# A change to a kernel

A Trainium2 kernel in raw Bass. Each change is traced through the code before it is run; then its result is given, and at the end why.

## The inputs

From the reference program:

~~~python
D_MODEL = 1024
BATCH = 1
SEQ = 512
DEPTH = 2
N_MIXERS = 2
HEAD_DIM = 128
N_MAIN_HEADS = 12
N_MEM_HEADS = 4
N_MEM = 256
INNER = (N_MAIN_HEADS + N_MEM_HEADS) * HEAD_DIM
MAIN_W = N_MAIN_HEADS * HEAD_DIM
MEM_W = N_MEM_HEADS * HEAD_DIM
RET_KEY_DIM = HEAD_DIM // 2
BLOCK_Q = 128
RET_CHUNK = 128
ROPE_BASE = 10000.0
EPS = 1e-6
NEG = -1e30
FOX_IN = 3 * MAIN_W + N_MAIN_HEADS + MEM_W + INNER
RET_IN = 2 * N_MAIN_HEADS * RET_KEY_DIM + MAIN_W + MEM_W + INNER
N_FOX = len(range(0, DEPTH, N_MIXERS))
N_RET = len(range(1, DEPTH, N_MIXERS))
DEPTH_2 = 1
DILATED_PATTERNS = ((128, 1), (512, 4), (2048, 16))
N_GROUPS = len(DILATED_PATTERNS)
HEADS_PER_GROUP = 4
N_HEADS_A = N_GROUPS * HEADS_PER_GROUP
QKV_WIDTH = N_HEADS_A * HEAD_DIM
ATTN_OUT = HEADS_PER_GROUP * HEAD_DIM
CONV_DIM = D_MODEL
CONV_WIDTH = 31
D_FF = 2816
FFN_CONV_WIDTH = 3
N_BUCKETS = 32
MAX_DISTANCE = 2048
IN_WIDTH = 3 * QKV_WIDTH + 2 * CONV_DIM + 2 * D_MODEL
RMS_EPS = 1e-6
LN_EPS = 1e-5
def setup_inputs(seed=0):
    out = dict(first_inputs(seed))
    for name, value in second_inputs(seed + 1).items():
        if name != "x":
            out[name + "_2"] = value
    return out
def setup_inputs(seed=0):
    import zlib
    import numpy as np
    out = dict(_drawn_inputs(seed))
    spreads = {}
    factors = {'mem_norm_g': 8.0, 'b_gate_2': 8.0, 'conv_ln_b_2': 3.381, 'ffn_conv_b_2': 3.38}
    for name, (base, spread) in spreads.items():
        noise = np.random.default_rng([zlib.crc32(name.encode()), seed]).standard_normal(out[name].shape)
        drawn = base * np.exp(spread * noise) if base else spread * noise
        out[name] = __import__('jax').numpy.asarray(drawn.astype(out[name].dtype))
    for name, factor in factors.items():
        out[name] = (out[name] * factor).astype(out[name].dtype)
    return out
~~~

## The kernel

This version passes the check below. Parts that the changes do not touch are left out, as marked.

~~~python
from contextlib import ExitStack
from typing import NamedTuple
import concourse.bass as bass
import numpy as np
from concourse import mybir
F32 = mybir.dt.float32
F32R = mybir.dt.float32r
BF16 = mybir.dt.bfloat16
ALU = mybir.AluOpType
ACT = mybir.ActivationFunctionType
AX = mybir.AxisListType.X
P = 128
S = 512
# ... lines 14 to 18 left out
HEADS = 12
# ... lines 20 to 22 left out
INNER = MAIN_W + MEM_W
FOX_IN = 3 * MAIN_W + HEADS + MEM_W + INNER
RET_IN = HEADS * P + MAIN_W + MEM_W + INNER
DK = P // 2
# ... lines 27 to 62 left out
    def bank(self, k, i=0):
# ... lines 64 to 95 left out
def build(nc, t, out):
# ... lines 97 to 99 left out
    with ctx:
# ... lines 101 to 140 left out
        with ExitStack() as one:
            Oh = sb("Oh", [P, INNER // P, S], F32R, one)
            Ol = sb("Ol", [P, INNER // P, S], F32R, one)
            Mh = sb("Mh", [P, KC, NMEM], F32R, one)
            Ml = sb("Ml", [P, KC, NMEM], F32R, one)
            with ExitStack() as memory:
                qm_high, qm_low = (sb(f"qm_{part}", [P, S], F32R, memory) for part in ("high", "low"))
            q = sb("q", [P, S], F32, one)
            k = sb("k", [P, S], F32, one)
            vm_low0 = sb("vm_low0", [P, S], F32R, one)
            with ExitStack() as squared:
                r_high = [sb(f"r_high{e}", [P, S], F32R, squared) for e in range(2)]
            with ExitStack() as memory:
                vm_high = [sb(f"vm_high{j}", [P, S], F32R, memory) for j in range(MT)]
            vtok = [sb(f"vtok{e}", [P, NT, P], F32, one) for e in range(2)]
            with ExitStack() as halves:
                turned_low = sb("turned_low", [P, 1280], F32R, halves)
            probs = sb("probs", [P, 1280], F32, one)
            with ExitStack() as halves:
                probs_high = sb("probs_high", [P, 1280], F32R, halves)
            with ExitStack() as memory:
                pm_high = sb("pm_high", [P, MT * S], F32R, memory)
            probsT = sb("probsT", [P, 1280], F32, one)
            z0, gate0 = sb("z0", [P, S], F32, one), sb("gate0", [P, S], F32, one)
            with ExitStack() as halves:
                k_low = sb("k_low", [P, S], F32R, halves)
            with ExitStack() as memory:
                km_high, km_low = (sb(f"km_{part}", [P, NMEM], F32R, memory) for part in ("high", "low"))
            z1 = sb("z1", [P, S], F32, one)
            with ExitStack() as halves:
                probs_low = sb("probs_low", [P, 1280], F32R, halves)
            gate1 = sb("gate1", [P, S], F32, one)
            rcos = sb("rcos", [P, S], F32, one)
            rsin = sb("rsin", [P, S], F32, one)
            z, gate = (z0, z1), (gate0, gate1)
            with ExitStack() as squared:
                r_low = [sb(f"r_low{e}", [P, S], F32R, squared) for e in range(2)]
            with ExitStack() as memory:
                sb("filler4", [P, S], F32, memory)
                vm_low = [vm_low0, sb("vm_low1", [P, S], F32R, memory)]
            ob = [sb(f"ob{e}", [P, S], F32, one) for e in range(2)]
            ztanh = sb("ztanh", [P, S], F32, one)
            with ExitStack() as memory:
                pm_low = sb("pm_low", [P, MT * S], F32R, memory)
            decay = [sb(f"decay{e}", [P, S], F32, one) for e in range(2)]
            mean_r = sb("mean_r", [P, P], F32R, one)
        f_x, f_a, f_b, f_one = probs[0:HEADS, 0:S], probs[0:HEADS, S:2 * S], probsT[0:HEADS, 0:S], probsT[0:HEADS, S:2 * S]
        cbias, cdiag = decay[0], decay[1]
# ... lines 189 to 194 stand in the diff
            C = sb("C", [P, KC, S], F32, two)
            Ah = sb("Ah", [P, JOINED, S], F32R, two)
            Al = sb("Al", [P, JOINED, S], F32R, two)
            rms1 = sb("rms1", [P, S], F32, two)
            yc = sb("yc", [P, S], F32, two)
            mg, ta, tc = sq, sq2, acc
            with ExitStack() as conv:
                cin = sb("cin", [P, KC, S + CONV - 1], F32, conv)
            with ExitStack() as norm:
                squares = sb("squares", [P, KC, S], F32, norm)
            Cl = sb("Cl", [P, KC, S], F32R, two)
            Ch = sb("Ch", [P, KC, S], F32R, two)
            with ExitStack() as dil:
                dq = [sb(f"dq{g}", [P, S], F32, dil) for g in range(GROUPS)]
                dk = [sb(f"dk{g}", [P, S], F32, dil) for g in range(GROUPS)]
                dv = [sb(f"dv{g}", [P, NT, P], F32, dil) for g in range(GROUPS)]
                dvT = sb("dvT", [P, S], F32, dil)
                dS = sb("dS", [P, TILES * P], F32, dil)
                dST = sb("dST", [P, TILES * P], F32, dil)
                btab = sb("btab", [P, JOINED, 2 * 256], F32, dil)
                dstat = sb("dstat", [P, 64], F32, dil)
                c_sum = sb("c_sum", [P, S], F32, dil)
                c_sq_sum = sb("c_sq_sum", [P, S], F32, dil)
                swap = sb("swap", [P, 2 * P + 2 * NT], F32, dil)
                swap_in = sb("swap_in", [P, 2, 8 * NT], F32, dil)
                swap_out = sb("swap_out", [P, 8 * NT], F32, dil)
            ctanh = dq[0][:, :]
            with ExitStack() as mix:
                Gh = sb("Gh", [P, KC, S], F32R, mix)
                Gl = sb("Gl", [P, KC, S], F32R, mix)
                ya = sb("ya", [P, S], F32, mix)
                mixed = sb("mixed", [P, S], F32, mix)
                sb("filler3", [P, 3072 + 512], F32, mix)
                ta_next, tc_next = (sb(f"t{x}_next", [P, S], F32, mix) for x in "ac")
        with ExitStack() as three:
            with ExitStack() as mixed_out:
                Y = sb("Y", [P, KC, S], F32, mixed_out)
            xtok = sb("xtok", [P, NT, D], F32, three)
# ... lines 233 to 240 left out
        PV = pb("PV")
# ... lines 242 to 298 left out
        r_scores, r_decayed, r_pv, r_high_made, r_ms, r_rms, r_out = (sem(x) for x in ("r_scores", "r_decayed", "r_pv", "r_high_made", "r_ms", "r_rms", "r_out"))
        r_half = sem("r_half")
        r_low_made = sem("r_low_made")
        r_swap, r_roped, r_tanh, r_table = (sem(x) for x in ("r_swap", "r_roped", "r_tanh", "r_table"))
# ... lines 303 to 326 left out
        class Own:
            def __init__(self, eng, s):
                self.eng, self.s, self.base, self.k = eng, s, 0, 0
            def mark(self, ins):
                ins.then_inc(self.s, 1)
                self.k += 1
            def settle(self):
                self.eng.wait_ge(self.s, self.base + self.k)
            def turns(self, first, last, per, i):
                self.start = self.base + self.k
                self.base, self.k, self.per = self.start + (i - first) * per, 0, per
                self.end = self.start + (last - first) * per
# ... lines 339 to 341 left out
        view = lambda w, rows=8: w.rearrange("(c p) n -> p c n", p=P)
# ... lines 343 to 351 left out
        def source(name, i, b):
# ... lines 353 to 362 left out
            if name == "ret":
                return w_ret, i * P + b * HEADS * DK if b < 2 else i * (2 * P) + Z_RET + (b - 2) * P, 0, 8
# ... lines 365 to 369 left out
            if name == "dil":
                j, (g, c) = b // 9, DIL_BLOCKS[b % 9]
                return w_win, c * QKV + (g * JOINED + j) * P, 0, 8
            if name == "mix":
                if isinstance(i, int) and i < 2:
                    i, b = MIX_FIRST[4 * i + b]
                return ((w_win, i * P + GATES0, 0, 8), (w_win, i * P + (GATES0 + D), 0, 8), (w_pw, i * P, 0, 8),
                        (w_ao, i * P, 0, 4))[b]
            if name == "out":
                return w_o2, i * (2 * P) + b * P, 0, 8
            if name == "up":
                return w_up, i * P + b * D_FF, 0, 8
            if name == "down":
                return w_dn, 0, i * 2 + b, 8
        TURNS = {"fox": HEADS, "val0": 1, "vm0": 1, "vm1": 1, "mem0": MEM_HEADS, "wo0": KC // 2, "val1": 1, "ret": HEADS // 2,
                 "mem1": MEM_HEADS, "wo1": KC // 2, "glu": KC, "dil": 1, "mix": KC, "out": KC // 2,
                 "up": FC, "down": FC // 2}
        def rows_of(name, i, b, ahead):
            n = PH[name].n(i, b) + ahead
            if isinstance(n, int):
                of = next(x for x in reversed(order) if PH[x].B <= n)
                return source(of, *divmod(n - PH[of].B, PH[of].nb))[3]
            return 4 if name == "mix" and b + ahead == 3 else 8
        def pairs(name):
            return 1 if PH[name].nb % RING == 0 else 2
        PART = ((0, 4 * P), (4 * P, 3 * P), (7 * P, 4 * P), (11 * P, 4 * P))
        SCORE_AT = (((0, 0), (0, P), (1, 0), (1, 2 * P)), ((0, 0), (0, 2 * P), (1, 0), (1, 2 * P)))
        def unit(lay, i):
            if lay:
                return TILES0 * P + 2 * P * i, 2 * P
            return max(0, 2 * i - 1) * P, P if i == 0 else 2 * P
        def ret_place(e, j):
            bank, at = ((A[e], 0), (A[2 + e], 0), (PV, 2 * P * e), (A[2 + e], 3 * P))[j]
            return bank[:, at:at + S - j * P]
        ret_sum = (PV, A[0])
        others = (VT, PV, *proj)
        vm_bank = [(VT, proj[PH["mem" + str(L)].bank(1)]) for L in range(2)]
        v_banks = ((others, A, (proj[1], proj[0], VT, PV)), (A, others, A))
        def by_columns(x):
# ... lines 409 to 418 stand in the diff
        MEM_SQUARED, Y_SQUARED, Y_ROOTED = NT, NT + MT, 2
        FOX_SCALED, FOX_HIGH, FOX_P_HIGH, FOX_LOW = 2 * (HEADS - 1), 2 * HEADS, HEADS * (NT - 1), HEADS
        R_VALUE_LOW = FOX_LOW + MT
        block = ctx.enter_context(nc.Block())
        @block.sync
        def _(sp):
            def load(name, i, b, par=0):
                ph = PH[name]
                n, s = ph.n(i, b), ph.slot(par, b)
                w, col, row, rows = source(name, i, b)
                since(sp, w_used, n - (RING - 1))
                apart(sp, sp_turn)
                if name == "down":
                    sp.dma_start(wraw[s][:].rearrange("p c n -> p (c n)"), w[row * P:(row + 1) * P, :]).then_inc(w_landed[s], 16)
                elif name in ("val0", "val1", "vm0", "vm1"):
                    sp.dma_start(by_columns(wraw[s]), w[:, row:row + 2, col:col + S]).then_inc(w_landed[s], 16)
                else:
                    sp.dma_start(wraw[s][:, 0:rows, :], w[:, row:row + rows, bass.ds(col, P)]).then_inc(w_landed[s], 16)
            rows_by = lambda v, names="(a p) -> a p": v.rearrange(names, p=P)
            def load_x(part):
                at = slice(part * (D // X_PARTS), (part + 1) * (D // X_PARTS))
                sp.dma_start(xin[:, :, at], rows_by(t["x"][0], "(a p) n -> p a n")[:, :, at]).then_inc(in_x[part], 16)
            load_x(0)
            load("fox", 0, 0)
            load_x(1)
            load("fox", 0, 1)
            load_x(2)
            load_x(3)
            sp.dma_start(forget_w[:], w_fox[:, :, 3 * MAIN_W:3 * MAIN_W + COLS]).then_inc(in_forget, 16)
            load("fox", 0, 2)
            sp.dma_start(memin[:], rows_by(t["mem"][0], "(a p) n -> p a n")).then_inc(in_mem, 16)
            for x, row, rows in (("final_norm_g", V_FINAL, 8), ("mem_norm_g", V_MEM, 8),
                                 ("b_gate_2", V_BGATE, 16), ("conv_dw_b_2", V_DWB, 8), ("conv_ln_g_2", V_LNG, 8),
                                 ("conv_ln_b_2", V_LNB, 8), ("norm_mix_pre_2", V_MPRE, 8),
                                 ("norm_mix_post_2", V_MPOST, 8), ("norm_ffn_pre_2", V_FPRE, 8),
                                 ("norm_ffn_post_2", V_FPOST, 8)):
                v = t[x]
                v = v.rearrange("a n -> (a n)") if len(v.shape) == 2 else v
                sp.dma_start(vrows[row:row + rows, :], rows_by(v)).then_inc(in_vec, 16)
# ... lines 458 to 506 left out
        def _(pool):
            def split(name, i, b, par=0):
# ... lines 509 to 514 left out
                pool.tensor_tensor(wlo[s][:, 0:r, :], wraw[s][:, 0:r, :], whi[s][:, 0:r, :].bitcast(F32), ALU.subtract).then_inc(w_lo, 1)
# ... lines 516 to 519 left out
            for n in range(LO_AHEAD):
                pool.wait_ge(w_hi, n + 1)
                pool.tensor_tensor(wlo[n][:], wraw[n][:], whi[n][:].bitcast(F32), ALU.subtract).then_inc(w_lo, 1)
# ... lines 523 to 616 left out
            for p, (c, a, w) in enumerate(ENTRY):
# ... lines 618 to 622 left out
                at = slice(a, a + w)
                first, second = (sq, sq2) if c == 1 else (acc, (sq, sq2)[c % 2])
                pool.tensor_tensor(acc[:, at], first[:, at], second[:, at], ALU.add).then_inc(x_added, 1)
# ... lines 626 to 638 left out
        def _(act):
            own = Own(act, act_own)
            f = act.activation
            def split(name, i, b, par=0):
# ... lines 643 to 650 left out
                f(whi[s][:, 0:r, :], wraw[s][:, 0:r, :], ACT.Copy).then_inc(w_hi, 1)
# ... lines 652 to 660 left out
            def first_hi(n):
                act.wait_ge(w_landed[n], 16)
                f(whi[n][:], wraw[n][:], ACT.Copy).then_inc(w_hi, 1)
# ... lines 664 to 713 left out
            def copy_probsT(u, kind):
                act.wait_ge(turned, u + 1)
                if kind == "fox":
                    for j in range(NT):
                        ins = f(probs_high[:, TRI[j]:TRI[j] + S - j * P], A[j][:, 0:S - j * P], ACT.Copy)
                        if j < NT - 1:
                            ins.then_inc(p_high, 1)
                else:
                    for j in range(MT):
                        ins = f(pm_high[:, j * S:(j + 1) * S], A[j][:], ACT.Copy)
# ... lines 724 to 726 left out
            def mem_high_of(name, i, u, b):
                if b:
                    act.wait_ge(w_used, PH[name].n(i, 1) + 1)
                    f(km_high[:], proj[PH[name].bank(1, i)][:, 0:NMEM], ACT.Copy).then_inc(qk_high_made, 1)
                else:
                    act.wait_ge(qk_scaled, FOX_SCALED + (u - HEADS) + 1)
                    f(qm_high[:], proj[PH[name].bank(0, i)][:], ACT.Copy).then_inc(qk_high_made, 1)
# ... lines 734 to 738 left out
            def high_of(i, b):
                if i == 0:
                    act.wait_ge(evac, PH["fox"].g(0, b) + 1)
                    f((q_high, k_high)[b][:], (q, k)[b][:], ACT.Copy).then_inc(qk_high_made, 1)
# ... lines 743 to 745 left out
                f((q, k)[b][:, 0:P], src[:, 0:P], ACT.Copy)
                f((q_high, k_high)[b][:], src[:], ACT.Copy).then_inc(qk_high_made, 1)
# ... lines 748 to 771 left out
            def mem_values(L):
# ... lines 773 to 785 left out
                for j in range(MT):
                    f(vm_high[j][:], vm_bank[L][j][:], ACT.Copy).then_inc(v_out, 1)
                split(name, 0, 3)
            def ret_square(r, e):
# ... lines 790 to 793 left out
                f(r_high[e][:], osq[e][:], ACT.Copy).then_inc(r_high_made, 1)
# ... lines 795 to 805 left out
            def ret_swap(i, b):
# ... lines 807 to 809 left out
                for a in range(4):
                    ins = f(swapped[32 * a:32 * a + 32, :], src[32 * (a ^ 1):32 * (a ^ 1) + 32, :], ACT.Copy)
                ins.then_inc(r_swap, 1)
            def keep_values(L, group):
                for j in range(NT):
                    if j < NT - 1:
                        act.wait_ge(v_summed[L], (NT - 1) * group + j + 1)
                    else:
                        act.wait_ge(w_used, PH["val" + str(L)].n(0, 4 * group + 3) + 1)
                    f(split_values(group, j)[0], v_banks[L][group][j][:].rearrange("p (h n) -> p h n", h=4), ACT.Identity,
                      scale=(x_roots, v_roots)[L][:, j:j + 1]).then_inc(v_kept[L], 1)
            def value_turns(L):
                for b in range(HEADS):
                    if b in (4, 8):
                        keep_values(L, b // 4 - 1)
                    split("val" + str(L), 0, b)
                    if L == 0 and b < 2:
                        for c in range(4 * b, 4 * b + 4):
                            mem_high(c)
                    if L == 0 and b == 2:
                        high_of(0, 0)
                        high_of(0, 1)
                keep_values(L, 2)
            def ret_squares(i):
                ret_square(i * 2, 0)
                ret_square(i * 2 + 1, 1)
                ret_tanh(i, 1)
            def ret_roots(i):
                ret_rms(i * 2, 0)
                ret_rms(i * 2 + 1, 1)
            def ret_finish(i):
                ret_squares(i)
                ret_roots(i)
            def ret_turn(i):
                if i:
                    ret_finish(i - 1)
                split("ret", i, 0)
                since(act, r_roped, i * 2)
                ret_swap(i, 0)
# ... lines 849 to 854 stand in the diff
                    f(decayed_high[r % 2], decayed[r % 2][:], ACT.Copy).then_inc(r_high_made, 1)
                split("ret", i, 3)
                ret_tanh(i, 0)
            def wo_step(name, i, kk):
                ph = PH[name]
                L = int(name[-1])
                c = i * 2 + kk
                if isinstance(c, int):
                    col = lambda base: vec[:, base + c:base + c + 1]
                    xc, hc = X[:, c, :], Hh[:, c, :]
                else:
                    col = lambda base: vec[:, bass.ds(c + base, 1)]
                    xc = X[:, bass.ds(c, 1), :].rearrange("p a n -> p (a n)")
                    hc = Hh[:, bass.ds(c, 1), :].rearrange("p a n -> p (a n)")
                act.wait_ge(evac, ph.g(i, kk) + 1)
                apart(act, act_turn)
                f(hc, xc, ACT.Identity, scale=col(V_NORM + 8 if L == 0 else V_FINALPRE)).then_inc(h_hi, 1)
                since(act, acc_done, c + KC * L)
                apart(act, act_turn)
                f(sq[:], xc, ACT.Square).then_inc(sq_ready, 1)
                if L == 1:
                    f(sq2[:], xc, ACT.Square, scale=col(V_FINAL)).then_inc(sq2_ready, 1)
            def wo_turn(name, i, u):
                split(name, i, 0)
                if u:
                    exps(u - 1, MEMW, MEMAT)
                split(name, i, 1)
                if u:
                    copy_probsT(u - 1, "mem")
                split(name, i, 2)
                wo_step(name, i, 0)
                split(name, i, 3)
                wo_step(name, i, 1)
            split("fox", 0, 2)
            act.wait_ge(taken0, 2)
            z_and_v("fox", 0, 0)
            act.wait_ge(row_rooted, 1)
            value_turns(0)
            for i in range(1, HEADS):
# ... lines 894 to 954 left out
            def d_copy(h, x, bank):
                act.wait_ge(d_turned, 4 * h + x + 1)
                at, w = PART[x]
                f(dST[:, at:at + w], turn_bank[bank][:, 0:w], ACT.Copy).then_inc(d_out, 1)
            def d_result(h):
                act.wait_ge(d_pv, h + 1)
                f(Ah[:, h, :], PV[:], ACT.Copy).then_inc(d_hi, 1)
            def d_vtok(h, g):
                act.wait_ge(d_vturned, GROUPS * h + g + 1)
                f(dv[g][:].rearrange("p a b -> p (a b)"), VT[:], ACT.Copy).then_inc(d_v, 1)
# ... lines 965 to 985 left out
            def norm_high(b):
                if 6 <= b < 10:
                    for c in (2 * b - 12, 2 * b - 11):
                        act.wait_ge(l_gated, c + 1)
                        f(Ch[:, c, :], C[:, c, :], ACT.Copy, scale=0.5).then_inc(l_hi, 1)
# ... lines 991 to 1036 left out
            def mix_tanh(i, b):
                first = isinstance(i, int) and i < 2
                act.wait_ge(evac, (PH["mix"].G + 2 * i + b if first else PH["mix"].g(i, b)) + 1)
# ... lines 1040 to 1042 left out
                to = (ta_next, tc_next) if first and i == 1 else (ta, tc)
                f(to[b][:], mg[:], ACT.Tanh, scale=0.5, bias=col).then_inc(m_tanh, 1)
            def mix_hi(i):
                act.wait_ge(m_mixed, i + 1)
                apart(act, act_turn)
                f(Gh[:, i, :] if isinstance(i, int) else Gh[:, bass.ds(i, 1), :].rearrange("p a n -> p (a n)"),
                  mixed[:], ACT.Copy, scale=0.5).then_inc(m_hi, 1)
# ... lines 1050 to 1094 left out
            def last_keep(h):
                f(Y[:, KC - 1, h * HALF:(h + 1) * HALF], last_out[h][:, 0:HALF], ACT.Copy).then_inc(y_kept, 1)
# ... lines 1097 to 1109 left out
            def up_keep(p):
# ... lines 1111 to 1115 left out
                f(X[:, c, a:a + w], A[STAGE[p]][:, a:a + w], ACT.Copy).then_inc(x_kept, 1)
# ... lines 1117 to 1142 left out
            def up_last(i):
                act.wait_ge(u_f, i + 1)
                apart(act, act_turn)
                f(Fh[:, i, :] if isinstance(i, int) else Fh[:, bass.ds(i, 1), :].rearrange("p a n -> p (a n)"),
                  ff[:], ACT.Copy).then_inc(u_hi, 1)
            def keep_rows(k):
                act.wait_ge(o_turned, k + 1)
                f(xtok[:, k % NT, k // NT * S:(k // NT + 1) * S], VT[:], ACT.Copy).then_inc(o_act, 1)
            def up_turn(i, before, par):
                ph = PH["up"]
                for b, (src, dst) in enumerate(((ug, A[par]), (uv, A[2 + par]))):
# ... lines 1154 to 1192 left out
        def _(dve):
# ... lines 1194 to 1205 left out
            def first_low(c):
                dve.wait_ge(h_hi, c + 1)
                stt(Hl[:, c, :], x_bank[c][:], vec[:, V_NORM + c:V_NORM + c + 1], Hh[:, c, :].bitcast(F32),
                    ALU.mult, ALU.subtract).then_inc(h_ready, 1)
# ... lines 1210 to 1259 left out
            tt(f_a, f_a, f_x, ALU.subtract).then_inc(f_step, 1)
# ... lines 1261 to 1264 left out
            def mem_low(c):
                dve.wait_ge(mem_hi, c + 1)
                stt(Ml[:, c, :], A[c % 4][:, 0:NMEM], vec[:, V_MEM + c:V_MEM + c + 1], Mh[:, c, :].bitcast(F32),
                    ALU.mult, ALU.subtract).then_inc(mem_lo, 1)
# ... lines 1269 to 1271 left out
            def low_of(i, b):
                dve.wait_ge(qk_high_made, 2 * i + b + 1)
                src = proj[PH["fox"].bank(b, i)] if i else (q, k)[b]
                ins = tt((q_low, k_low)[b][:], src[:], (q_high, k_high)[b][:].bitcast(F32), ALU.subtract)
                ins.then_inc(evac if i else qk_low_made, 1)
            def low_values(L, group):
                for j in range(NT):
                    high, low = split_values(group, j)
                    dve.wait_ge(v_kept[L], NT * group + j + 1)
                    stt(low, v_banks[L][group][j][:].rearrange("p (h n) -> p h n", h=4), (x_roots, v_roots)[L][:, j:j + 1],
                        high.bitcast(F32), ALU.mult, ALU.subtract).then_inc(v_low, 1)
            def low_probs(u):
                for j in range(NT):
# ... lines 1285 to 1288 left out
                    at = slice(TRI[j], TRI[j] + S - j * P)
                    ins = tt(probs_low[:, at], A[j][:, 0:S - j * P], probs_high[:, at].bitcast(F32), ALU.subtract)
# ... lines 1291 to 1334 left out
            def head_out(u, head, last=False):
# ... lines 1336 to 1339 left out
                own.mark(dve.tensor_copy(ch(Oh, head), ob[0][:]))
                own.settle()
                ins = tt(ch(Ol, head), ob[0][:], ch(Oh, head).bitcast(F32), ALU.subtract)
# ... lines 1343 to 1346 left out
            def softmax_turn(name, i, u, before, head):
# ... lines 1348 to 1372 left out
                tt(qm_low[:], x, qm_high[:].bitcast(F32), ALU.subtract).then_inc(evac, 1)
# ... lines 1374 to 1376 left out
                tt(km_low[:], proj[ph.bank(1, i)][:, 0:NMEM], km_high[:].bitcast(F32), ALU.subtract).then_inc(evac, 1)
# ... lines 1378 to 1382 left out
            def mem_values(L):
                if L:
                    ret_low(HEADS - 2, 0)
                    ret_low(HEADS - 1, 1)
                    ret_gate(HEADS // 2 - 1, 1)
                    dve.wait_ge(r_table, HEADS)
                    ret_out(HEADS - 2, 0)
                    ret_out(HEADS - 1, 1)
                else:
                    softmax(HEADS - 1, FOXW, FOXAT)
                    gate_of(HEADS - 1)
                    low_probs(HEADS - 1)
                for j in range(MT):
                    dve.wait_ge(v_out, MT * L + j + 1)
                    tt(vm_low[j][:], vm_bank[L][j][:], vm_high[j][:].bitcast(F32), ALU.subtract).then_inc(v_low, 1)
            def mem_low_probs(u):
                for j in range(MT):
                    if j < MT - 1:
                        dve.wait_ge(p_high, FOX_P_HIGH + (u - HEADS) + 1)
                    else:
                        dve.wait_ge(probs_out, u + 1)
                    at = slice(j * S, (j + 1) * S)
                    ins = tt(pm_low[:, at], A[j][:], pm_high[:, at].bitcast(F32), ALU.subtract)
                ins.then_inc(p_low, 1)
            def ret_decay(r, e, pair):
                dve.wait_ge(r_scores, pair + 1)
                dve.wait_ge(in_decay[e], pair * 16 + 16)
                since(dve, r_pv, r - 1)
                for j in range(NT):
                    ins = tt(decayed[e][:, TRI[j]:TRI[j] + S - j * P], ret_place(e, j), decay[e][:, 0:S - j * P], ALU.mult)
                ins.then_inc(r_decayed, 1)
            def ret_out(r, e):
                dve.wait_ge(r_rms, r + 1)
                dve.wait_ge(r_table, r + 1)
                own.mark(stt(gate[e][:], gate[e][:], 0.5, A[2 + e][:], ALU.mult, ALU.mult))
                own.settle()
                own.mark(tt(ret_sum[e][:], ret_sum[e][:], gate[e][:], ALU.mult))
                own.settle()
                own.mark(dve.tensor_copy(ch(Oh, r), ret_sum[e][:]))
# ... lines 1422 to 1428 stand in the diff
                stt(gate[e][:], ztanh[:], 1.0, z[e][:], ALU.add, ALU.mult).then_inc(r_table, 1)
            def rope(i, b, dst):
                ph = PH["ret"]
                arrived("ret", i, b)
                dve.wait_ge(r_swap, i * 2 + (b + 1))
                tt(dst[:], proj[ph.bank(b)][:], rcos[:], ALU.mult).then_inc(evac, 1)
                own.mark(tt(swapped, swapped, rsin[:], ALU.mult))
                own.settle()
                dve.wait_ge(evac, ph.g(i, b) + 1)
                tt(dst[:], dst[:], swapped, ALU.add).then_inc(r_roped, 1)
            def ret_turn(i):
                ph = PH["ret"]
                if i:
                    ret_low(i * 2 - 2, 0)
                    ret_low(i * 2 - 1, 1)
                    ret_gate(i - 1, 1)
# ... lines 1445 to 1458 stand in the diff
                since(dve, r_table, i * 2)
                tt(z[1][:], proj[ph.bank(3)][:], rms[:], ALU.mult).then_inc(evac, 1)
            def wo_step(name, i, kk):
                ph = PH[name]
                L = int(name[-1])
                c = i * 2 + kk
                if isinstance(c, int):
                    col = lambda base: vec[:, base + c:base + c + 1]
                else:
                    col = lambda base: vec[:, bass.ds(c + base, 1)]
                arrived(name, i, 2 + kk)
                tt(ch(X, c), ch(X, c), proj[ph.bank(kk)][:], ALU.add).then_inc(evac, 1)
                dve.wait_ge(h_hi, c + (KC * (L + 1) + 1))
                stt(ch(Hl, c), ch(X, c), col(V_NORM + 8 if L == 0 else V_FINALPRE), ch(Hh, c).bitcast(F32),
                    ALU.mult, ALU.subtract).then_inc(h_ready, 1)
                dve.wait_ge(sq_ready, c + (KC * L + 1))
                if L == 1:
                    dve.wait_ge(sq2_ready, c + 1)
                    if isinstance(c, int) and c == 0:
                        own.mark(dve.tensor_copy(acc2[:], sq2[:]))
                    else:
                        own.settle()
                        own.mark(tt(acc2[:], acc2[:], sq2[:], ALU.add))
                if isinstance(c, int) and c == 0:
                    dve.tensor_copy(acc[:], sq[:]).then_inc(acc_done, 1)
                else:
                    dve.wait_ge(acc_done, c + KC * L)
                    tt(acc[:], acc[:], sq[:], ALU.add).then_inc(acc_done, 1)
            def wo_turn(name, i, u):
                if u:
                    softmax(u - 1, MEMW, MEMAT)
                    gate_of(u - 1)
                    mem_low_probs(u - 1)
                    head_out(u - 1, INNER // P - 1, True)
                wo_step(name, i, 0)
                wo_step(name, i, 1)
            for i in range(1, HEADS):
                softmax_turn("fox", i, i, "fox", i - 1)
            mem_values(0)
# ... lines 1498 to 1595 left out
            def d_diffs(h):
# ... lines 1597 to 1603 left out
                for oo in range(2):
                    ins = tt(by_layout(d_exps)[:, :, oo, :], m[:, :, oo, :], top, ALU.subtract)
# ... lines 1606 to 1618 left out
            def d_result(h):
                dve.wait_ge(d_hi, h + 1)
                tt(Al[:, h, :], PV[:], Ah[:, h, :].bitcast(F32), ALU.subtract).then_inc(d_lo, 1)
            def layer_norm(b):
                if b == 2:
                    dve.wait_ge(l_mean, 1)
                    for c in range(KC):
                        tt(C[:, c, :], C[:, c, :], A[3][:], ALU.subtract).then_inc(l_centred, 1)
# ... lines 1627 to 1636 left out
            def norm_low(b):
                if 7 <= b:
                    for c in (2 * b - 14, 2 * b - 13):
                        dve.wait_ge(l_hi, c + 1)
                        stt(Cl[:, c, :], C[:, c, :], 0.5, Ch[:, c, :].bitcast(F32), ALU.mult, ALU.subtract).then_inc(l_lo, 1)
# ... lines 1642 to 1702 left out
            def mix_lo(i):
                dve.wait_ge(m_hi, i + 1)
                stt(ch(Gl, i), mixed[:], 0.5, ch(Gh, i).bitcast(F32), ALU.mult, ALU.subtract).then_inc(m_lo, 1)
# ... lines 1706 to 1754 left out
            def up_low(p):
                c, a, w = ENTRY[p]
                dve.wait_ge(h_hi, 3 * KC + p + 1)
                stt(Hl[:, c, a:a + w], A[STAGE[p]][:, a:a + w], vec[:, V_FPRE + c:V_FPRE + c + 1], Hh[:, c, a:a + w].bitcast(F32),
                    ALU.mult, ALU.subtract).then_inc(h_ready, 1)
# ... lines 1760 to 1791 left out
            def up_lo(i):
                dve.wait_ge(u_hi, i + 1)
                tt(ch(Fl, i), ff[:], ch(Fh, i).bitcast(F32), ALU.subtract).then_inc(u_lo, 1)
            def up_turn(i, before, par):
                ph = PH["up"]
                own.settle()
                first = isinstance(i, int) and i == 1
                for b, src in enumerate((ug, uv)):
                    arrived("up", i, b)
                    bank = (PV, A[3])[b] if first else proj[ph.bank(b)]
                    tt(src[:, FFC - 1:FFC - 1 + S], bank[:], rms[:], ALU.mult).then_inc(evac, 1)
                    if before and b == 0:
                        if first:
# ... lines 1805 to 1808 left out
                for b, (src, dst) in enumerate(((ug, A[par]), (uv, A[2 + par]))):
# ... lines 1810 to 1831 left out
            for i in range(NT):
                for h in range(2):
                    y, at = y_bank[i][h][:], slice(h * S, (h + 1) * S)
# ... lines 1835 to 1838 left out
                for h in range(2):
                    y, at = y_bank[i][h][:], slice(h * S, (h + 1) * S)
                    stt(xtok[:, i, at], y, y_roots[:, i:i + 1], xtok[:, i, at], ALU.mult, ALU.add).then_inc(o_dve, 1)
        @block.tensor
        def _(pe):
            mm = pe.matmul
            def products(name, i, b, kk, acts, n=S, first=True, last=True, chunks=KC, each=None, par=0, bank=None, free=None):
                ph = PH[name]
                s = ph.slot(par, b)
                if first:
# ... lines 1849 to 1852 left out
                for c in range(chunks):
# ... lines 1854 to 1856 left out
                    mm(dst, whi[s][:, c, :], xh, start=(first and c == 0), stop=False)
# ... lines 1858 to 1957 left out
            def fox_scores(u):
# ... lines 1959 to 1964 left out
                for i in range(1, NT):
                    to, at, w = A[i][:, 0:P * (i + 1)], slice(i * P, (i + 1) * P), P * (i + 1)
# ... lines 1967 to 1969 left out
            def mem_scores(name, i, u):
                pe.wait_ge(evac, PH[name].g(i, 1) + 1)
                pe.wait_ge(probs_out, u)
                for j in range(NT):
                    to, at = A[j][:, 0:NMEM], slice(j * P, (j + 1) * P)
                    mm(to, qm_high[:, at], km_high[:], start=True, stop=False)
                    mm(to, qm_high[:, at], km_low[:], start=False, stop=False)
                    mm(to, qm_low[:, at], km_high[:], start=False, stop=True).then_inc(scores, 1)
# ... lines 1978 to 1991 left out
            def weigh_values(u, kind):
                if kind == "fox":
                    pe.wait_ge(p_low, u + 1)
                else:
                    pe.wait_ge(p_low, FOX_LOW + (u - HEADS) + 1)
                    pe.wait_ge(v_low, low_count(u))
                    head = slice((u - HEADS) % MEM_HEADS * P, (u - HEADS) % MEM_HEADS * P + P)
                since(pe, o_done, u)
                if kind == "fox":
                    for j in range(NT):
                        to, of, at = PV[:, j * P:S], slice(j * P, (j + 1) * P), slice(TRI[j], TRI[j] + S - j * P)
                        mm(to, Oh[:, u, of], probs_high[:, at], start=(j == 0), stop=False)
                        mm(to, Oh[:, u, of], probs_low[:, at], start=False, stop=False)
                        ins = mm(to, Ol[:, u, of], probs_high[:, at], start=False, stop=(j == NT - 1))
                else:
                    for j in range(MT):
                        at = slice(j * S, (j + 1) * S)
# ... lines 2009 to 2012 left out
            def mem_values(L):
                name = "vm" + str(L)
                pe.wait_ge(mem_lo, KC)
                if L:
                    pe.wait_ge(r_roped, HEADS)
                else:
                    fox_scores(HEADS - 1)
                for b in range(4):
                    s = PH[name].slot(0, b)
                    if b == 1 and L:
                        for e in range(2):
                            ret_mean(HEADS - 2 + e, e)
                    if b == 3 and L == 0:
                        turn_probs(HEADS - 1, "fox")
                    pe.wait_ge(w_lo, PH[name].n(0, b) + 1)
                    high, low = by_columns(whi[s]), by_columns(wlo[s])
                    for j in range(MT):
                        if b == 0 and j == 1:
                            pe.wait_ge(evac, PH["mem" + str(L)].g(0, 0))
                        for c in range(2):
                            x = 2 * b + c
                            y, at = vm_bank[L][j][:], slice(j * P, (j + 1) * P)
                            mm(y, Mh[:, x, at], high[:, c, :], start=(x == 0), stop=False)
                            mm(y, Ml[:, x, at], high[:, c, :], start=False, stop=False)
                            ins = mm(y, Mh[:, x, at], low[:, c, :], start=False, stop=(x == KC - 1))
                    ins.then_inc(w_used, 1)
            def softmax_turn(name, i, u, before):
                if name == "fox":
                    fox_scores(u - 1)
                    if i == 1:
                        pe.wait_ge(v_low, HEADS - 3)
                    products(name, i, 0, 0, H, par=i)
                    if i == 1:
                        pe.wait_ge(v_low, HEADS)
                    products(name, i, 1, 1, H, par=i, each=lambda c: turn_probs(u - 1, before) if c == 4 else None)
                    products(name, i, 2, 2, H, par=i, each=lambda c: weigh_values(u - 1, before) if c == 4 else None)
                    return
                if before == "mem":
                    mem_scores(name, i - 1, u - 1)
                products(name, i, 0, 0, H, par=i, each=lambda c: weigh_values(u - 1, before) if c == 4 and before == "fox" else None)
                if i == 0:
                    pe.wait_ge(v_low, low_count(u))
                products(name, i, 1, 1, M, NMEM, par=i)
                if before == "mem":
# ... lines 2057 to 2089 stand in the diff
                return lambda c: (ret_mean(i * 2, 0), ret_mean(i * 2 + 1, 1)) if c == 4 else None
            def ret_turn(i):
                products("ret", i, 0, 0, H, each=ret_means(i - 1) if i else None)
                products("ret", i, 1, 1, H)
                products("ret", i, 2, 2, H)
                pe.wait_ge(v_low, R_VALUE_LOW + HEADS)
                ret_scores(i)
                products("ret", i, 3, 3, H)
                ret_values(i * 2, 0)
                ret_values(i * 2 + 1, 1)
                ret_values_low(i * 2, 0)
                ret_values_low(i * 2 + 1, 1)
            def wo_turn(name, i, u):
                if u:
                    mem_scores("mem" + name[-1], MEM_HEADS - 1, u - 1)
                def last_rows(c):
                    if c == 5:
                        turn_probs(u - 1, "mem")
                for b in range(2):
                    products(name, i, b, b, (Oh, Ol, 0), last=False, each=last_rows if u and b else None)
                def last_head(c):
                    if c == 2:
                        weigh_values(u - 1, "mem")
                    if c == KC - 1:
                        pe.wait_ge(o_last, int(name[-1]) + 1)
                for b in range(2):
                    products(name, i, 2 + b, b, (Oh, Ol, KC), first=False, each=last_head if u and b == 0 else None)
            def statistics(k, bank=VT, source=acc):
                pe.wait_ge(acc_done, k)
                mm(bank[:], mean_d[:], source[:], start=True, stop=True).then_inc(stats, 1)
            def values_of(L, b, ready=0):
                ph = PH["val" + str(L)]
                s, banks = ph.slot(0, b), v_banks[L][b // 4]
                pe.wait_ge(w_lo, ph.n(0, b) + 1)
                high, low = by_columns(whi[s]), by_columns(wlo[s])
                parts = [(c, j) for c in range(2) for j in range(NT)]
                if b % 4 == 3:
                    parts = [(c, j) for j in range(NT) for c in range(2)]
                for c, j in parts:
                    x, y, at = b % 4 * 2 + c, banks[j][:], slice(j * P, (j + 1) * P)
# ... lines 2130 to 2335 left out
            for h in range(2):
                y, of = last_out[h][:, 0:HALF], slice(h * HALF, (h + 1) * HALF)
# ... lines 2338 to 2365 left out
            def entry_block(p, bank, at):
                c, a, w = ENTRY[p]
                pe.wait_ge(h_ready, 3 * KC + p + 1)
                to, of = bank[:, a:a + w], slice(a, a + w)
# ... lines 2370 to 2442 left out
            def down_part(f, i, h):
                s = dn.slot(f // 2 % 2, f % 2)
                y, at, w = y_bank[i][h][:], slice(i * P, (i + 1) * P), slice(4 * h, 4 * h + 4)
# ... lines 2446 to 2489 left out
def tables():
# ... lines 2491 to 2493 left out
    at = np.arange(P)
# ... lines 2495 to 2497 left out
    half = DK // 2
# ... lines 2499 to 2504 left out
    out["c_decay"] = np.where(dist[None] >= 0, np.exp(lg[:, None, None] * np.maximum(dist, 0)[None]) * DK ** -0.5, 0.0).astype(f)
    exact = BUCKETS // 2
    hot = np.zeros((BUCKETS + 1, HOT_ALL), f)
    for g, (window, r, step) in enumerate(((128, 1, 1), (512, 4, 4), (2048, 16, 4))):
# ... lines 2509 to 2535 left out
~~~

## The check

Each version is built for the chip and then run in the instruction-level simulator with its race detector on. The run must end, and the outputs must be finite and agree with the reference within bounds. A version can fail by a data race, a semaphore race, a deadlock, NaN or inf, wrong values, a read of memory that it has not written, or a refusal by the build. The simulator fills memory that was never written with NaN and refuses most reads of bytes that still belong to an earlier tile.

## Change 1, to the kernel above

~~~diff
--- before.py
+++ after.py
@@ -189,6 +189,7 @@
         osq, decayed = (sq2, sq), (probsT, probs)
         decayed_high = [x[:, HEADS:HEADS + 4, :].rearrange("p c n -> p (c n)")[:, 0:1280] for x in (Oh, Ol)]
         decayed_low = (probs_high[:], turned_low[:])
+        roped_high, roped_low = (Oh[:, HEADS + 3, :], Ol[:, HEADS + 3, :]), (qm_high[:], qm_low[:])
         maskf, acc2 = sq2[:, 0:P], z[0]
         q_high, k_high, q_low = r_high[0], r_high[1], r_low[1]
         with ExitStack() as two:
@@ -409,10 +410,18 @@
             return x[:].rearrange("p c n -> p (c n)").rearrange("p (c n) -> p c n", c=2)
         def low_count(u):
             return R_VALUE_LOW + (HEADS + MT if u >= HEADS + MEM_HEADS else 0)
-        def weighed(r):
-            return 4 * (r // 2) + r % 2 + 1
-        def squared(r):
-            return weighed(r) + 2
+        def k_high_count(i):
+            return 5 * i + 1
+        def low_counts(i):
+            return 6 * i + 1, 6 * i + 2
+        def weighed_high(r):
+            return 5 * (r // 2) + r % 2 + 2
+        def squared_high(r):
+            return 5 * (r // 2) + r % 2 + 4
+        def weighed_low(r):
+            return 6 * (r // 2) + r % 2 + 3
+        def squared_low(r):
+            return 6 * (r // 2) + r % 2 + 5
         def split_values(group, j):
             at = slice(4 * group, 4 * group + 4), slice(j * P, (j + 1) * P)
             return Oh[:, at[0], at[1]], Ol[:, at[0], at[1]]
@@ -849,6 +858,8 @@
                 split("ret", i, 1)
                 act.wait_ge(r_roped, i * 2 + 1)
                 ret_swap(i, 1)
+                act.wait_ge(r_roped, i * 2 + 2)
+                f(roped_high[1], k[:], ACT.Copy).then_inc(r_high_made, 1)
                 split("ret", i, 2)
                 for r in (i * 2, i * 2 + 1):
                     act.wait_ge(r_decayed, r + 1)
@@ -1422,7 +1433,7 @@
                 own.settle()
                 tt(ch(Ol, r), ret_sum[e][:], ch(Oh, r).bitcast(F32), ALU.subtract).then_inc(r_out, 1)
             def ret_low(r, e):
-                dve.wait_ge(r_high_made, squared(r))
+                dve.wait_ge(r_high_made, squared_high(r))
                 tt(r_low[e][:], osq[e][:], r_high[e][:].bitcast(F32), ALU.subtract).then_inc(r_low_made, 1)
             def ret_gate(i, e):
                 dve.wait_ge(r_tanh, i * 2 + (e + 1))
@@ -1445,14 +1456,20 @@
                     ret_out(i * 2 - 2, 0)
                     ret_out(i * 2 - 1, 1)
                 rope(i, 0, q)
+                dve.wait_ge(r_roped, i * 2 + 1)
+                own.mark(dve.tensor_copy(roped_high[0], q[:]))
+                own.settle()
+                tt(roped_low[0], q[:], roped_high[0].bitcast(F32), ALU.subtract).then_inc(r_low_made, 1)
                 rope(i, 1, k)
+                dve.wait_ge(r_high_made, k_high_count(i))
+                tt(roped_low[1], k[:], roped_high[1].bitcast(F32), ALU.subtract).then_inc(r_low_made, 1)
                 arrived("ret", i, 2)
                 since(dve, r_table, i * 2 - 1)
                 tt(z[0][:], proj[ph.bank(2)][:], rms[:], ALU.mult).then_inc(evac, 1)
                 ret_decay(i * 2, 0, i)
                 ret_decay(i * 2 + 1, 1, i)
                 for r in (i * 2, i * 2 + 1):
-                    dve.wait_ge(r_high_made, weighed(r))
+                    dve.wait_ge(r_high_made, weighed_high(r))
                     tt(decayed_low[r % 2], decayed[r % 2][:], decayed_high[r % 2].bitcast(F32), ALU.subtract).then_inc(r_low_made, 1)
                 ret_gate(i, 0)
                 arrived("ret", i, 3)
@@ -2057,33 +2074,41 @@
                     turn_probs(u - 1, before)
                 products(name, i, 2, 2, H, par=i, each=lambda c: weigh_values(u - 1, before) if c == 5 and before == "mem" else None)
             def ret_scores(i):
-                pe.wait_ge(r_roped, i * 2 + 2)
+                q_low_made, k_low_made = low_counts(i)
+                pe.wait_ge(r_high_made, k_high_count(i))
+                pe.wait_ge(r_low_made, q_low_made)
                 since(pe, r_decayed, i * 2)
                 since(pe, r_out, i * 2)
-                for e, j in ((0, 0), (1, 0), (0, 2), (1, 1), (0, 1), (1, 3), (0, 3), (1, 2)):
-                    rows = slice(DK * e, DK * e + DK)
-                    if (e, j) == (1, 2):
-                        pe.wait_ge(r_half, i + 1)
-                    ins = mm(ret_place(e, j), k[rows, j * P:(j + 1) * P], q[rows, j * P:S], start=True, stop=True)
-                    if (e, j) == (0, 2):
-                        ins.then_inc(r_half, 1)
+                for n, (x, y) in enumerate(((roped_high[1], roped_high[0]), (roped_high[1], roped_low[0]), (roped_low[1], roped_high[0]))):
+                    if n == 2:
+                        pe.wait_ge(r_low_made, k_low_made)
+                    for e, j in ((0, 0), (1, 0), (0, 2), (1, 1), (0, 1), (1, 3), (0, 3), (1, 2)):
+                        rows = slice(DK * e, DK * e + DK)
+                        if (e, j) == (1, 2):
+                            pe.wait_ge(r_half, 5 * i + 2 * n + 1)
+                        if (e, j) == (0, 2) and n:
+                            pe.wait_ge(r_half, 5 * i + 2 * n)
+                        first = n == 0 and (e, j) in ((0, 0), (1, 0), (0, 2), (1, 1), (0, 1))
+                        ins = mm(ret_place(e, j), x[rows, j * P:(j + 1) * P], y[rows, j * P:S], start=first, stop=(n == 2 and (e, j) in ((0, 0), (1, 0), (0, 3), (1, 3), (1, 2))))
+                        if (e, j) == (0, 2) or (e, j) == (1, 2) and n < 2:
+                            ins.then_inc(r_half, 1)
                 ins.then_inc(r_scores, 1)
             def ret_weigh(e, j, x, y, start=False, stop=False):
                 return mm(ret_sum[e][:, j * P:S], x, y[:, TRI[j]:TRI[j] + S - j * P], start=start, stop=stop)
             def ret_values(r, e):
                 pe.wait_ge(r_decayed, r + 2 - e)
-                pe.wait_ge(r_high_made, weighed(r))
+                pe.wait_ge(r_high_made, weighed_high(r))
                 for j in range(NT):
                     at = slice(j * P, (j + 1) * P)
                     ret_weigh(e, j, Oh[:, r, at], decayed_high[e], start=(j == 0))
                     ret_weigh(e, j, Ol[:, r, at], decayed_high[e])
             def ret_values_low(r, e):
-                pe.wait_ge(r_low_made, weighed(r))
+                pe.wait_ge(r_low_made, weighed_low(r))
                 for j in range(NT):
                     ins = ret_weigh(e, j, Oh[:, r, j * P:(j + 1) * P], decayed_low[e], stop=(j == NT - 1))
                 ins.then_inc(r_pv, 1)
             def ret_mean(r, e):
-                pe.wait_ge(r_low_made, squared(r))
+                pe.wait_ge(r_low_made, squared_low(r))
                 mm(A[2 + e][:], mean_r[:], r_high[e][:], start=True, stop=False)
                 mm(A[2 + e][:], mean_r[:], r_low[e][:], start=False, stop=True).then_inc(r_ms, 1)
             def ret_means(i):
~~~

### Trace

1. Hunks in order.
 - Aliases: `roped_high` = (`Oh[:, 15, :]`, `Ol[:, 15, :]`) and `roped_low` = (`qm_high`, `qm_low`).
 - Counts: `weighed` and `squared` become separate high and low counts, plus `k_high_count` and `low_counts`.
 - ACT `ret_turn`: a wait on `r_roped`, then a copy of `k` into `Ol[:, 15, :]`, incrementing `r_high_made`.
 - DVE `ret_low`: the new count name.
 - DVE `ret_turn`: the q split into chunk 15 of Oh and `qm_high`, the k low into `qm_low`, two more `r_low_made` increments, one more `own.mark`.
 - PE: `ret_scores` becomes three passes of F32R products over A[0..3] and PV with more `r_half` steps; `ret_values`, `ret_values_low` and `ret_mean` take new counts.

2. Where do the new operands live? INNER // P is 16, so HEADS + 3 = 15 is the last chunk. `decayed_high` takes elements 0:1280 of chunks 12 to 15; chunk 15 begins at 1536, so the two are disjoint. `qm_high, qm_low` are taken in a stack that closes just before `q = sb("q", ...)` and `k = sb("k", ...)`, all [P, S] at 4 bytes. Read as a stack allocator, `qm_high` has the bytes of `q`, and `qm_low` those of `k`. Thus q's low part is made in place over q, and k's low part is made in place over k.

3. Is k finished when ACT reads it? DVE order in a turn is: `rope(i, 0, q)`, wait `r_roped` at 2i+1, copy q into Oh chunk 15, settle, `tt(roped_low[0], q[:], ...)`, then `rope(i, 1, k)`, whose add increments `r_roped` to 2i+2. ACT waits for 2i+2. The PSUM page of the Trainium skill calls the VectorE queue strict FIFO and says engine-attached updates fire on completion, so the later add's increment stands behind the write of k. `act.wait_ge(r_roped, i * 2 + 2)` makes k complete for ACT's read.

4. In-place k: `tt(roped_low[1], k[:], roped_high[1]...)` waits `k_high_count(i)`, so ACT has finished reading k and writing the high part. Input and output are the same elements in the same order, both 4 bytes. `tensor_tensor` on fp32 runs at 1×, so no split-half access arises. DVE's own write of k is ordered through `r_roped`, ACT and back. The q side's read-after-write is covered by `own.mark` and `own.settle`.

5. Do the high counts match? ACT increments in turn 0: k=1, decayed pair=2, 3. Turn 1 begins with `ret_finish(0)`: 4, 5, then k=6, decayed 7, 8. Formulas: `k_high_count(1)`=6, `weighed_high(2)`=7, `squared_high(0)`=4, `squared_high(1)`=5. Turn 5: squares of pair 4 are 24, 25, k=26, decayed 27, 28; the final squares are 29, 30, and `squared_high(10)`=29. All agree.

6. Low counts on DVE: turn 0 gives q=1, k=2, decayed 3, 4. Turn 1 begins with `ret_low` 5, 6, then q=7, k=8, decayed 9, 10. `low_counts(1)`=(7, 8), `weighed_low(2)`=9, `squared_low(0)`=5. The last: turn 5 q=31, k=32, decayed 33, 34, final squares 35, 36; `squared_low(11)`=36. They agree. Each of these semaphores has one incrementing engine in the printed lines.

7. `ret_scores` inputs. Pass 0 reads k high (guarded by 5i+1) and q high, whose DVE write precedes the q-low increment at 6i+1. Pass 1 adds q low, under the same wait. Pass 2 reads k low after `pe.wait_ge(r_low_made, k_low_made)`. The removed wait on `r_roped` is implied by `r_high_made`. All operands are F32R written by ACT or DVE outputs, and both operands of each product use the same 64 rows.

8. Row tiles sharing a bank. From `ret_place`: e=0 uses A[0], A[2], PV cols 0:256, A[2] cols 384:512; e=1 uses A[1], A[3], PV cols 256:512, A[3] cols 384:512. Only PV is shared across row tiles. The PSUM page warns that two row tiles writing one bank at once collide. For i=0: (0,2) makes 1; (1,2) waits 1 and makes 2; pass 1 (0,2) waits 2 and makes 3; (1,2) waits 3 and makes 4; pass 2 (0,2) waits 4 and makes 5; (1,2) waits 5. Turn 1 waits 6 for its first (1,2), after its (0,2) made 6. Five increments per turn fit 5i. Could turn 1's (0,2) meet turn 0's (1,2)? The latter carries `r_scores`, and `since(pe, r_decayed, i * 2)` comes between.

9. Accumulation bits. Starts are at (0,0) A[0], (1,0) A[1], (0,2) PV, (1,1) A[3], (0,1) A[2], pass 0 only. The start clears its whole bank on all four quadrants, since M is 128. (1,3), (0,3), (1,2) follow in those banks without start on columns not yet written, so they overwrite. Had they kept start, partial sums would lose their bits; the listed set prevents that. Passes 1 and 2 then find set bits and add. Stop falls on the last matmul of each bank in pass 2. Sum is kh·qh + kh·ql + kl·qh, which omits only the low-low term.

10. Reuse in turn i+1. DVE's `rope` overwrites q, hence q low, and the copy overwrites Oh chunk 15. PE's reads of them end before `r_scores`, carried by the last matmul, and `ret_decay` waits `r_scores` at i+1 earlier on DVE. k follows the same route, and Ol chunk 15, which ACT writes, follows it through ACT's wait on `r_roped`. Middle trip i=3: `rope(3, 0, q)` stands after `ret_decay(4, 0, 2)` and its wait for 3. At turn 0, `arrived("ret", 0, 0)` follows the PE product, behind wo0's reads of chunk 15. After turn 5, mem1's qm writes hang on `qk_scaled`, which the printed names place with DVE's later softmax work, itself behind `ret_decay`.

11. Could a cycle form? ACT now waits `r_roped` 2i+2 before `split("ret", i, 2)`. That needs PE product 1 and the two swaps, all ahead of product 2. DVE waits `k_high_count(i)` before evacuating product 2, and ACT's copy of k needs nothing from that evacuation. PE's products 0 to 2 precede `ret_scores`; its k-low wait is met by DVE before `ret_decay`, which waits for PE. The mean inside product 0 needs 6(i-1)+5, made at the start of DVE's turn. No cycle is visible.

12. The extra `own.mark`: a rolled loop would need its `per` changed in `turns`. PE indexes `Oh[:, r, at]` and DVE indexes `decayed_low[r % 2]` with plain integers, so the ret turns are unrolled and `k` counts itself. The definition of `swapped` is left out; whether it shares chunk 15 cannot be read here, nor can other readers of that chunk in omitted lines.

13. Weighing: no fault in counts, PV serialization, flags or aliasing. The riskiest access is ACT's read of k, closed by `act.wait_ge(r_roped, i * 2 + 2)`; next is the shared PV bank, closed by the chained `r_half` waits. The forecast is a pass, with some doubt left for the unseen placement of `swapped`.

Verdict before the run: it passes the check (chance of passing: 85 in 100).

### Result

The version passed the check.

## Why change 1 passed

A near version failed with a data race:

~~~text
PsumBankConflict: PSUM bank conflict (core 0): PE WRITE(PV) and the earlier PE WRITE(PV) both use PSUM bank 6, partitions 0-31, and nothing orders them: the earlier instruction is PE instruction #2823 and engine PE is only synchronized with PE instructions through #2818. PSUM collision: two Tensor Engine matmuls from different row tiles (stationary operands at SBUF partitions 64 and 0, tiling mode 64x128) write the same PSUM bank quadrant (partitions 0-127 and 0-127) without ordering. The PE array runs different row tiles of one tiling mode concurrently; on trn2 this is NRT error 1004 (PSUM_COLLISION) at 4 or more fp32 columns per matmul and silently wrong sums at 1-2 columns.
[cut]
~~~

From that version to this one:

~~~diff
--- before.py
+++ after.py
@@ -2086,8 +2086,10 @@
                         rows = slice(DK * e, DK * e + DK)
                         if (e, j) == (1, 2):
-                            pe.wait_ge(r_half, 3 * i + n + 1)
+                            pe.wait_ge(r_half, 5 * i + 2 * n + 1)
+                        if (e, j) == (0, 2) and n:
+                            pe.wait_ge(r_half, 5 * i + 2 * n)
                         first = n == 0 and (e, j) in ((0, 0), (1, 0), (0, 2), (1, 1), (0, 1))
-                        ins = mm(ret_place(e, j), x[rows, j * P:(j + 1) * P], y[rows, j * P:S], start=first, stop=(n == 2))
-                        if (e, j) == (0, 2):
+                        ins = mm(ret_place(e, j), x[rows, j * P:(j + 1) * P], y[rows, j * P:S], start=first, stop=(n == 2 and (e, j) in ((0, 0), (1, 0), (0, 3), (1, 3), (1, 2))))
+                        if (e, j) == (0, 2) or (e, j) == (1, 2) and n < 2:
                             ins.then_inc(r_half, 1)
                 ins.then_inc(r_scores, 1)
~~~

The riskiest place is PV, the only bank in `ret_scores` that both row tiles write: `(0, 2)` takes its stationary rows from partition 0 and `(1, 2)` from partition 64. The PSUM and TensorE pages of the Trainium skill say that row tiles may run at once and that software must keep two of them from accessing one bank at the same time; the message applies the same rule.

With one pass, one handover per turn was enough. Three passes add a return: `(1, 2)` ends pass n, and `(0, 2)` of pass n+1 writes PV again three matmuls later. The near version incremented `r_half` only on `(0, 2)`, so nothing ordered that return. Its message names tiles at partitions 64 and 0. From #2818 to #2823 is five instructions, as from `(0, 2)` to `(1, 2)` within a pass, so the later write is likely the next pass's `(0, 2)`.

Here `if (e, j) == (0, 2) and n:` waits for 5i + 2n, the value that `(1, 2)` of pass n-1 makes. In turn 0 the chain is 1 to 5; turn 1's `(1, 2)` first waits for 6. Across turns, `since(pe, r_decayed, i * 2)` separates the writes.

The diff also narrows `stop` to each bank's last writer; the message does not concern that.

On a chip. No chip run of this version is shown, and a pass in the simulator leaves that open.

The trace in hindsight. The forecast was right. Step 8 decided it: it found that only PV is shared by the two row tiles and ran the `r_half` values 1 to 5, then 6, with the cross-turn order from `r_decayed`. The counts in steps 5 and 6 recompute: 29 for `squared_high(10)`, 36 for `squared_low(11)`. The last part of step 10 (mem1's writes hanging on `qk_scaled`) and step 12's remark on `swapped` rested on left-out lines; the pass settles both for the simulator only.

To carry over. When a sequence of matmuls from two row tiles into one PSUM bank is repeated in several passes, check the handover in both directions: within a pass, and from the last writer of one pass back to the first writer of the next.
